# A change to a kernel

A Trainium2 kernel in raw Bass. Each change is traced through the code before it is run; then its result is given, and at the end why.

## The inputs

From the reference program:

~~~python
D_MODEL = 1024
BATCH = 1
SEQ = 512
DEPTH = 4
N_MIXERS = 3
D_FF = 4 * D_MODEL
Q_BLOCK = 128
ROPE_BASE = 10000.0
EPS = 1e-6
NEG_INF = -1e30
MLA_HEADS = 8
MLA_Q_RANK = 256
MLA_KV_RANK = 128
MLA_NOPE = 128
MLA_ROPE = 64
MLA_V = 128
SB_HEADS = 16
SB_HEAD_DIM = D_MODEL // SB_HEADS
RET_HEADS = 4
RET_KEY_DIM = D_MODEL // RET_HEADS
RET_VAL_DIM = 2 * D_MODEL // RET_HEADS
RET_CHUNK = 128
N_MLA_LAYERS = (DEPTH + 2) // 3
N_SB_LAYERS = (DEPTH + 1) // 3
N_RET_LAYERS = DEPTH // 3
DEPTH_2 = 1
HEAD_DIM = 64
ROPE_DIMS = HEAD_DIM // 4
ROPE_THETA = 500000.0
NORM_EPS = 1e-6
NEG_INF_2 = -1e30
NSA_HEADS = 8
NSA_KV_GROUPS = 2
NSA_Q_PER_KV = NSA_HEADS // NSA_KV_GROUPS
CMP_BLOCK = 32
CMP_STRIDE = 16
CMP_HIDDEN = 256
SLC_BLOCK = 64
SLC_TOPN = 16
FORCE_SCORE = 1e3
WIN = 512
NSA_QBLOCK = 64
DIL_PATTERNS = ((128, 1), (512, 4), (2048, 16))
DIL_GROUPS = len(DIL_PATTERNS)
DIL_HEADS_PER_GROUP = 4
DIL_WIDTH = DIL_HEADS_PER_GROUP * HEAD_DIM
DIL_BLOCK = 128
def setup_inputs(seed=0):
    out = dict(first_inputs(seed))
    for name, value in second_inputs(seed + 1).items():
        if name != "x":
            out[name + "_2"] = value
    return out
def setup_inputs(seed=0):
    import zlib
    import numpy as np
    out = dict(_drawn_inputs(seed))
    spreads = {}
    factors = {'mla_q_norm': 4.087,
     'ret_gn_g': 2.841,
     'norm1_g_2': 5.163,
     'nsa_q_norm_2': 8.0,
     'nsa_k_norm_2': 8.0,
     'cmp_pe_k_2': 8.0,
     'cmp_pe_v_2': 7.553,
     'dil_q_norm_2': 8.0,
     'dil_k_norm_2': 8.0,
     'norm2_g_2': 13.544}
    for name, (base, spread) in spreads.items():
        noise = np.random.default_rng([zlib.crc32(name.encode()), seed]).standard_normal(out[name].shape)
        drawn = base * np.exp(spread * noise) if base else spread * noise
        out[name] = __import__('jax').numpy.asarray(drawn.astype(out[name].dtype))
    for name, factor in factors.items():
        out[name] = (out[name] * factor).astype(out[name].dtype)
    return out
~~~

## The kernel

This version passes the check below. Parts that the changes do not touch are left out, as marked.

~~~python
from collections import Counter, namedtuple
from contextlib import ExitStack
import numpy as np
import concourse.bass as bass
from concourse import mybir
T = 512
D = 1024
P = 128
C = D // P
TB = T // P
FF = 4 * D
LAYERS = 4
# ... lines 13 to 15 left out
RING = 4
AHEAD = 2
LIN_BANKS = 4
MLA_H, MLA_NOPE, MLA_ROPE, MLA_V = 8, 128, 64, 128
SB_H, SB_D = 16, 64
# ... lines 21 to 37 left out
SPLIT_AHEAD = 3
GATHERS = 6
ADA_COLS = 1536
# ... lines 41 to 46 stand in the diff
IN_NORM = (6, 7)
KV_NORM = (6, 5)
Q_MEANS = 4
UNITS = 18
STATS = 2 * UNITS
ARENA = 52
MIXERS = ("mla", "sb", "ret", "mla")
# ... lines 54 to 72 left out
PHASE_OFFSET = {"mla": 2 * T, "ret": 2 * T, "peer": 2 * T}
# ... lines 74 to 92 left out
def build(nc, wstream, u_rows, v_rows, ada, ada_first, vecs, mats, phase, x_in, positions, out, stages):
# ... lines 94 to 97 left out
    with ctx:
        def sb(name, shape, dt=f32):
            return ctx.enter_context(nc.sbuf_tensor(name, shape, dt))
        def sem(name):
            return ctx.enter_context(nc.semaphore(name))
# ... lines 103 to 107 left out
        rinv = rows[:, ARENA + C, :]
# ... lines 109 to 114 left out
        ones = lasting[:, T:T + P]
        vec = lasting[:, T + P:T + P + VEC_COLS]
        scalars = sb("scalars", [P, 192])
        cond = scalars[:, 0:C]
        mod = scalars[:, C:7 * C]
        gain = scalars[:, 7 * C:11 * C]
        gates = scalars[:, 11 * C:11 * C + TB * 24].rearrange("p (a n) -> p a n", a=TB)
        same = sb("same", [P, 8 * E2_PART], f16)
        small = sb("small", [P, 32])
# ... lines 124 to 129 stand in the diff
        ident, rot_mla, rot_nsa, window = (mat[:, i, :] for i in range(4))
        flat = arena[:, :, :].rearrange("p c t -> p (c t)")
        h16 = h[:, :, :].bitcast(f16).rearrange("p c (a t) -> p c a t", a=2)
# ... lines 133 to 135 left out
        ada_sum = flat[:, 40 * T:40 * T + 6 * D]
# ... lines 137 to 144 left out
        def v(name, i=0, n=1):
            return vec[:, VEC_AT[name] + i:VEC_AT[name] + i + n]
# ... lines 147 to 153 left out
        s_slot = [sem(f"slot_loaded{i}") for i in range(RING)]
        s_used = sem("slot_used")
        s_tile = sem("tile_done")
        s_evac = sem("tile_read")
# ... lines 158 to 161 left out
        s_whigh = sem("weights_high")
        s_wlow = sem("weights_low")
        s_hhigh = sem("input_high")
        s_hlow = sem("input_low")
# ... lines 166 to 168 left out
        s_sq = sem("squares")
        s_mean = sem("token_means")
        s_mroot = sem("token_roots")
# ... lines 172 to 177 stand in the diff
        s_normed_out = sem("output_normed")
        s_adah = sem("modulation_high")
        s_adal = sem("modulation_low")
        s_adag = sem("modulation_summed")
        s_adax = sem("modulation_taken")
        s_norms = sem("token_norms_spread")
# ... lines 184 to 189 left out
        s_scaled = sem("scaled")
        s_h = sem("h_ready")
        s_x = sem("x_updated")
        s_vd = sem("vector_chain")
# ... lines 194 to 394 left out
        def _(sp):
# ... lines 396 to 399 left out
            def stream(lo, hi, freed=s_used):
                whole = (hi - lo) // RING if lo >= RING else 0
# ... lines 402 to 429 left out
            for n, (kind, layer) in enumerate(stages):
                end = at + slots_of((kind, layer))
# ... lines 432 to 435 left out
                elif kind in PHASE_WIDTHS:
# ... lines 437 to 441 left out
                    lo = PHASE_OFFSET.get(kind, 0)
# ... lines 443 to 462 left out
            for m in range(C):
                sp.wait_ge(s_x, C * (x_updates(stages) - 1) + m + 1)
# ... lines 465 to 467 left out
        def _(pool):
            def weights_low(j, loops=0):
                pool.wait_ge(s_whigh, loops + (j + 1))
                nc.gpsimd.tensor_tensor(halves[:, j % RING, 1, :], ring[:, j % RING, :], halves[:, j % RING, 0, :],
                                        ALU.subtract).then_inc(s_wlow, 1)
# ... lines 473 to 475 left out
            nc.gpsimd.memset(ones[:, :], 1.0).then_inc(s_ones, 1)
            nc.gpsimd.memset(epsb[:, :], EPS).then_inc(s_ones, 1)
# ... lines 478 to 484 stand in the diff
                            weights_low(lo + j, i * RING)
                for n in range(lo + whole * RING, hi):
                    weights_low(n)
            done, end, updates = 0, 0, 0
            for n, stage in enumerate(stages):
# ... lines 490 to 502 stand in the diff
                    for n in range(SB_H // 2 * PAIR):
                        pool.wait_ge(s_logh, n + 1)
                        pair = stick_log16[:, PAIR * (n // PAIR % 2) + n % PAIR]
                        nc.gpsimd.tensor_tensor(pair[:, 1], stick_soft[n % 4], pair[:, 0], ALU.subtract)\
                            .then_inc(s_logl, 1)
# ... lines 508 to 516 stand in the diff
            first = n_slots - slots_of(stages[-1]) + 8 + E2_PART + U1_FIRST
            lows(done, first + SPLIT_AHEAD)
            step = 0
# ... lines 520 to 547 left out
        def _(pe):
            seen = Counter()
            def bank():
                t = seen["tile"]
                if t >= LIN_BANKS:
                    pe.wait_ge(s_evac, t - LIN_BANKS + 1)
                seen["tile"] += 1
                return ps[:, t % LIN_BANKS, :]
            def slot():
                n = seen["slot"]
                pe.wait_ge(s_wlow, n + 1)
                seen["slot"] += 1
                return n % RING
            def wait(s, key, n=0):
                seen[key] += n
                if seen[key]:
                    pe.wait_ge(s, seen[key])
            def sum_squares(squares, stat=None, n=T):
                b = bank()
                for k, sq in enumerate(squares):
                    wait(s_sq, "sq", 1)
# ... lines 569 to 585 stand in the diff
                for k in range(0, C, 2):
                    if k < 4:
                        wait(s_first_pairs, "first_pairs", 1)
                    else:
# ... lines 590 to 599 stand in the diff
                    token_means(h[:, m, :], OUT_NORM[0], False, True)
                    token_norms(OUT_NORM[1])
            def ada_groups(m):
                for g in (2 * m - 2, 2 * m - 1):
                    if g % 2 == 0:
                        wait(s_adal, "adal", 1)
                    if seen["adag"] >= 2:
                        pe.wait_ge(s_adax, seen["adag"] - 1)
                    nc.tensor.matmul(ps[:, 6 + g % 2, :], ones16, ada_high[:, g * T:g * T + T], start=True, stop=False)
# ... lines 609 to 616 stand in the diff
                        mm = split_tile(b, w, slice(k * P, k * P + P), h16[:, k], k == 0, k == C - 1)
                        if k == C - 1:
                            mm.then_inc(s_used, 1)
            def split_tile(out_, buf, slot_cols, act16, first, last):
                high, low = halves[:, buf, 0, slot_cols], halves[:, buf, 1, slot_cols]
                nc.tensor.matmul(out_, high, act16[:, 0, :], start=first, stop=False)
                nc.tensor.matmul(out_, high, act16[:, 1, :], start=False, stop=False)
                return nc.tensor.matmul(out_, low, act16[:, 0, :], start=False, stop=last)
            def split_tokens(out_, buf, slot_cols, act16, toks, first, last):
                high, low = halves[:, buf, 0, slot_cols], halves[:, buf, 1, slot_cols]
                nc.tensor.matmul(out_, act16[:, 0, toks], high, start=first, stop=False)
                nc.tensor.matmul(out_, act16[:, 0, toks], low, start=False, stop=False)
                return nc.tensor.matmul(out_, act16[:, 1, toks], high, start=False, stop=last)
# ... lines 630 to 636 stand in the diff
                            w = slot()
                        mm = split_tile(b, w, slice((k % 8) * P, (k % 8 + 1) * P), a, k == 0, k == len(inputs) - 1)
                        if k % 8 == 7:
                            mm.then_inc(s_used, 1)
                    after(m)
            def linear_tokens(halves_):
                for _ in range(halves_):
                    banks = [bank() for _ in range(TB)]
                    for s in range(4):
                        w = slot()
# ... lines 647 to 787 left out
            def stick_breaking():
# ... lines 789 to 846 left out
                for p in range(SB_H // 2 + 1):
                    last = p == SB_H // 2
# ... lines 849 to 957 left out
            def nsa():
                input_norm(h)
                first = seen["tile"]
                def stat(m):
                    if m in unit_rows:
                        u = unit_rows.index(m)
                        wait(s_sq, "sq", 1)
                        mm = nc.tensor.matmul(ps[0:STATS, 6, :], window[:, STATS - 2 * u:2 * STATS - 2 * u],
                                              y[:, u % 4, :], start=(u == 0), stop=(u == UNITS - 1))
                        if u == UNITS - 1:
                            mm.then_inc(s_stat, 1)
                def turn(u, src, n):
                    if u == 0:
                        pe.wait_ge(s_gains, 4)
                        pe.wait_ge(s_rr, 1)
                        pe.wait_ge(s_evac, first + 20)
# ... lines 974 to 978 left out
                    lo = P * (u % UNITS)
                    nc.tensor.matmul(ps[:, 6 + u % 2, 0:n], spreads[:, lo:lo + P], y[0:STATS, 5, 0:n], start=True, stop=True)\
                        .then_inc(s_spread, 1)
                turns = iter(range(UNITS))
                def some_turns(n):
                    for _ in range(n):
# ... lines 985 to 997 stand in the diff
                        w = slot()
                        for tb in range(TB):
                            for k in range(2):
                                mm = split_tokens(banks[tb], w, slice(k * T, k * T + T), h16[:, 2 * s + k],
# ... lines 1002 to 1011 left out
                wait(s_pe, "pe", 4)
# ... lines 1013 to 1210 left out
        def _(act):
# ... lines 1212 to 1215 left out
            def weights_high(n, loops=0, slots=0):
                at = seen["used"] + n
                act.wait_ge(s_slot[at % RING], loops * (16 * slots // RING) + 16 * (at // RING + 1))
                nc.scalar.activation(ring[:, at % RING, :], ring[:, at % RING, :], ACT.Copy,
                                     scale=W_SCALE).then_inc(s_wscaled, 1)
                act.wait_ge(s_wscaled, loops * slots + (at + 1))
                nc.scalar.activation(halves[:, at % RING, 0, :], ring[:, at % RING, :], ACT.Copy).then_inc(s_whigh, 1)
            def feed(upto):
                while seen["fed"] < min(upto, n_slots):
                    feed_one(seen["fed"])
# ... lines 1226 to 1241 left out
            def weighted(dst, slots=0, scale=1.0, func=ACT.Copy):
                b = tile(slots)
                nc.scalar.activation(dst, b, func, scale=scale / W_SCALE).then_inc(s_evac, 1)
            def copy(dst, slots=0, scale=1.0, func=ACT.Copy, n=T):
                b = tile(slots)
                nc.scalar.activation(dst, b[:, 0:n], func, scale=scale).then_inc(s_evac, 1)
            def square(dst, src):
                nc.scalar.activation(dst, src, ACT.Square).then_inc(s_sq, 1)
                seen["sq"] += 1
            def rms(dst, features, n=T):
                b = tile()
                nc.scalar.activation(dst[:, 0:n], b[:, 0:n], ACT.Sqrt, scale=1.0 / features,
                                     bias=epsb[:, 0:1]).then_inc(s_evac, 1)
            def mean_roots(place):
                seen["mean"] += 1
                act.wait_ge(s_mean, seen["mean"])
                nc.scalar.activation(mean_root, ps[:, place, 0:TB], ACT.Sqrt, scale=1.0 / D,
                                     bias=epsb[:, 0:1]).then_inc(s_mroot, 1)
            def x_square(k, squares, updates):
                if updates:
# ... lines 1262 to 1268 stand in the diff
                for k in range(C):
                    act.wait_ge(s_scaled, seen["scaled"] + k + 1)
                    if shift is not None:
                        nc.scalar.activation(h16[:, k, 0], y[:, k, :], ACT.Identity,
                                             bias=mod[:, shift + k:shift + k + 1]).then_inc(s_hhigh, 1)
                    else:
# ... lines 1275 to 1280 stand in the diff
                nc.scalar.preload_act_table_set("sqrt_and_others")
                for k in range(C):
                    out_tile(k, tile(slots))
                    if late and k == 6:
                        b = tile()
                        nc.scalar.activation(mod[:, 2 * C:6 * C], b[:, 2 * C:6 * C], ACT.Copy).then_inc(s_evac, 1)
                mean_roots(OUT_NORM[0])
# ... lines 1288 to 1292 left out
            def row_blocks(rows, places):
# ... lines 1294 to 1296 left out
                for i in range(len(rows) + lag + 3):
                    if i < len(rows):
# ... lines 1299 to 1302 left out
                        nc.scalar.activation(buf, buf, ACT.Exp, scale=q_neg[:, r.qb:r.qb + 1],
                                             bias=row_bias[:, i % 4:i % 4 + 1],
# ... lines 1305 to 1326 left out
            def mla():
# ... lines 1328 to 1340 left out
                for root, place, features in ((kv_root, KV_NORM[0], 128), (q_root, Q_MEANS, 256)):
                    seen["latmean"] += 1
                    act.wait_ge(s_latmean, seen["latmean"])
                    nc.scalar.activation(root, ps[:, place, 0:TB], ACT.Sqrt, scale=1.0 / features,
                                         bias=eps_weighted[:, 0:1]).then_inc(s_latroot, 1)
                copy(y[:, 3, :])
                trig((1,))
                scale = (MLA_NOPE + MLA_ROPE) ** -0.5
# ... lines 1349 to 1357 left out
                for m in range(8):
# ... lines 1359 to 1365 left out
                    nc.scalar.activation(arena[:, 20 + m, :], ps[:, 4 + m % 4, :], ACT.Identity,
                                         scale=kv_inv[:, m // 2:m // 2 + 1]).then_inc(s_evac, 1)
                feed(seen["used"] + AHEAD)
                row_blocks(mla_rows(), mla_places)
                output(late=seen["x"] == 0)
            def ffn(with_ada):
                split_input(3 * C)
                t0, u0, r0, d0 = seen["tile"], seen["used"], seen["relu"], seen["hid"]
                with act.Fori(0, FF // P // 8) as i:
                    for j in range(8):
                        weights_high(j + AHEAD, i, 8)
                        relu = (rinv, tmp)[j % 2][:, :]
                        if d0 or j >= 2:
                            act.wait_ge(s_hidl, i * 8 + (d0 + j - 1))
                        else:
                            act.wait_ge(s_hidl, i * 8)
                        wait_count(s_used, i * 8 + (u0 + j + 1))
                        nc.scalar.activation(relu, ps[:, (t0 + j) % LIN_BANKS, :], ACT.Relu,
                                             scale=1.0 / W_SCALE).then_inc(s_evac, 1)
                        wait_count(s_evac, i * 8 + (t0 + j + 1))
                        nc.scalar.activation(relu, relu, ACT.Square).then_inc(s_relu, 1)
                        wait_count(s_relu, i * 8 + (r0 + j + 1))
                        nc.scalar.activation(hidden[:, bass.ds(i * 8 + j, 1), 0, :]
                                             .rearrange("p o t -> p (o t)"), relu, ACT.Copy).then_inc(s_hid, 1)
# ... lines 1390 to 1394 left out
                u0 = seen["used"]
                for n in range(FF // P):
# ... lines 1397 to 1403 left out
                    if n % 4 == 3:
                        act.wait_ge(s_used, u0 + n + 1)
# ... lines 1406 to 1410 left out
            def stick_breaking():
# ... lines 1412 to 1432 left out
                for p in range(SB_H // 2 + 1):
                    last = p == SB_H // 2
# ... lines 1435 to 1511 left out
            def nsa():
# ... lines 1513 to 1515 left out
                for m in range(20):
# ... lines 1517 to 1522 left out
                    else:
                        for g in range(NSA_G):
                            for odd in range(2):
                                last = nc.scalar.activation(arena[64 * odd:64 * odd + 64, m, 256 * g:256 * g + 256],
                                                            b[64 * g:64 * g + 64, odd:T:2], ACT.Copy,
                                                            scale=1.0 / W_SCALE)
                        last.then_inc(s_evac, 1)
                def roots(n):
                    seen["stat"] += 1
                    act.wait_ge(s_stat, seen["stat"])
                    nc.scalar.activation(y[0:STATS, 4, 0:n], ps[0:STATS, 6, 0:n], ACT.Sqrt, scale=1.0 / HD,
                                         bias=epsb[0:STATS, 0:1]).then_inc(s_statr, 1)
# ... lines 1535 to 1538 left out
                for kind in range(2):
                    for m in range(2):
# ... lines 1541 to 1544 left out
                        nc.scalar.activation(cmp_h[:, at:at + 2, 0:N_CMP], b, ACT.Gelu_apprx_tanh,
                                             scale=1.0 / W_SCALE).then_inc(s_evac, 1)
# ... lines 1547 to 1702 left out
        def _(dve):
            seen = Counter()
            def link(ins):
                seen["vd"] += 1
                ins.then_inc(s_vd, 1)
                dve.wait_ge(s_vd, seen["vd"])
            def tiles(n):
                seen["tile"] += n
                dve.wait_ge(s_evac, seen["tile"])
            def mul(out_, a, b):
                return nc.vector.tensor_tensor(out_, a, b, ALU.mult)
            def add(out_, a, b):
                return nc.vector.tensor_tensor(out_, a, b, ALU.add)
            def scaled(out_, a, factor, b):
                return nc.vector.scalar_tensor_tensor(out=out_, in0=a, scalar=factor, in1=b, op0=ALU.mult,
                                                      op1=ALU.mult)
            def biased(lo, hi):
                link(add(mod[:, lo:hi], mod[:, lo:hi], v("ada_b", 6 * C * seen["layer"] + lo, hi - lo)))
            def new_gain(n):
                g = v("norm_g", (4 * seen["layer"] + n) * C, C)
                at = 3 * C * (n // 2) + (1 + n % 2) * C
                dst = gain[:, n * C:(n + 1) * C]
                if n % 2:
                    mul(dst, mod[:, at:at + C], g).then_inc(s_vd, 1)
                else:
                    nc.vector.scalar_tensor_tensor(out=dst, in0=mod[:, at:at + C], scalar=1.0, in1=g,
                                                   op0=ALU.add, op1=ALU.mult).then_inc(s_vd, 1)
                seen["vd"] += 1
# ... lines 1731 to 1746 left out
            def ada_third(third, chunks=range(C)):
                for k in chunks:
# ... lines 1749 to 1756 left out
                    if k == 0:
                        nc.vector.tensor_scalar(dst, src, cond[:, 0:1], None, ALU.mult).then_inc(s_adas, 1)
                    else:
                        dve.wait_ge(s_adas, n)
                        nc.vector.scalar_tensor_tensor(out=dst, in0=src, scalar=cond[:, k:k + 1], in1=dst,
                                                       op0=ALU.mult, op1=ALU.add).then_inc(s_adas, 1)
                    seen["ada"] += 1
            def inverse(buf, n=T):
                link(nc.vector.reciprocal(buf[:, 0:n], buf[:, 0:n]))
            def halve(pair, src, done, last_done):
                nc.vector.tensor_copy(pair[:, 0], src).then_inc(done, 1)
                seen["vd"] += 1
                dve.wait_ge(done, seen["vd"])
                nc.vector.tensor_tensor(pair[:, 1], src, pair[:, 0], ALU.subtract).then_inc(last_done, 1)
            def head_low(r, gi):
                dve.wait_ge(s_oh, seen["group"] + 1)
                nc.vector.tensor_tensor(r.dest[:, 1], ps[r.out_lo:r.out_lo + r.out_n, 6 + gi % 2, :], r.dest[:, 0],
                                        ALU.subtract).then_inc(s_o, 1)
                seen["group"] += 1
            def inverse_roots():
                seen["norms"] += 1
                dve.wait_ge(s_mroot, seen["norms"])
                nc.vector.reciprocal(mean_inv, mean_root).then_inc(s_minv, 1)
            def norms(place, begun=False):
                if not begun:
                    inverse_roots()
                dve.wait_ge(s_norms, seen["norms"])
                return ps[:, place, :]
            def square_pairs(squares):
                seen["xsq"] += C
# ... lines 1787 to 1798 stand in the diff
                        scaled(y[:, k, :], x[:, k, :], g, inverse_).then_inc(s_scaled, 1)
                        seen["scaled"] += 1
                    if k:
                        j = k - 1
                        dve.wait_ge(s_scaled, seen["scaled"] - int(k < C))
                        dve.wait_ge(s_hhigh, seen["hhigh"] + k)
                        if shift is None:
                            nc.vector.tensor_tensor(h16[:, j, 1], y[:, j, :], h16[:, j, 0], ALU.subtract)\
                                .then_inc(s_hlow, 1)
                        else:
                            nc.vector.scalar_tensor_tensor(out=h16[:, j, 1], in0=y[:, j, :],
                                                           scalar=mod[:, shift + j:shift + j + 1], in1=h16[:, j, 0],
# ... lines 1811 to 1817 stand in the diff
                    tiles(C)
                    modulation((1, 2))
                    tiles(1)
                else:
                    tiles(C)
                finish(which)
            def output_sum(m):
                if m == 1:
                    seen["osq"] += C
                dve.wait_ge(s_osq, seen["osq"] - C + m + 1)
                if m > 1:
                    dve.wait_ge(s_osum, seen["osum"])
                add(rinv, h[:, 0, :] if m == 1 else rinv, h[:, m, :]).then_inc(s_osum, 1)
                seen["osum"] += 1
            def finish(which):
                inverse_ = norms(OUT_NORM[1])
                for k in range(C):
                    scaled(y[:, k, :], y[:, k, :], gain[:, which * C + k:which * C + k + 1], inverse_)\
                        .then_inc(s_normed_out, 1)
                dve.wait_ge(s_normed_out, seen["out"] + C)
                dve.wait_ge(s_x, seen["out"] + POOL_ADDS)
                for k in range(POOL_ADDS, C):
                    add(x[:, k, :], x[:, k, :], y[:, k, :]).then_inc(s_x, 1)
                seen["out"] += C
# ... lines 1842 to 1864 left out
            def row_blocks(rows, places, between):
# ... lines 1866 to 1869 left out
                for i in range(len(rows) + lag + 4):
                    if i < len(rows):
# ... lines 1872 to 1889 left out
                        nc.vector.tensor_scalar(row_bias[:, i % 4:i % 4 + 1], low, q_inv[:, r.qb:r.qb + 1], None,
                                                ALU.mult).then_inc(s_negmax, 1)
# ... lines 1892 to 1908 left out
            def mla():
                first = seen["mla"] == 0
                for k, name in enumerate(("q_norm", "q_norm", "kv_norm")):
                    own = latent_gains[k]
                    at = v(name, 2 * seen["mla"] + k) if k < 2 else v(name, seen["mla"])
                    last = nc.vector.tensor_scalar(own, at, 1.0 / W_SCALE, None, ALU.mult)
# ... lines 1915 to 1920 stand in the diff
                        dve.wait_ge(s_latgain, seen["mla"] + 1)
                    dve.wait_ge(s_lath, 3 * seen["mla"] + k + 1)
                    nc.vector.scalar_tensor_tensor(out=latent16[:, k, 1], in0=ps[:, (seen["tile"] + k) % LIN_BANKS, :],
                                                   scalar=latent_gains[k], in1=latent16[:, k, 0], op0=ALU.mult,
                                                   op1=ALU.subtract).then_inc(s_evac, 1)
# ... lines 1926 to 1928 left out
                nc.vector.reciprocal(kv_inv, kv_root).then_inc(s_latinv, 1)
# ... lines 1930 to 1941 left out
                nc.vector.tensor_copy(rinv, ps[:, KV_NORM[1], :]).then_inc(s_latcopied, 1)
                dve.wait_ge(s_latcopied, seen["mla"] + 1)
                for m in range(8):
# ... lines 1945 to 1948 left out
                    if m == 0:
                        tiles(6)
                    mul(arena[:, 12 + m, :], ps[:, (seen["tile"] + m) % LIN_BANKS, :], rinv)\
                        .then_inc(s_evac, 1)
                seen["tile"] += 16
                row_blocks(mla_rows(), mla_places,
                           lambda i: ada_third(1, (i // 4,)) if first and i % 4 == 3 else None)
                if seen["mla"] == 0:
                    ada_third(2)
                output(1, late=seen["mla"] == 0)
# ... lines 1959 to 1964 stand in the diff
                        if with_ada:
                            ada_step(i, j, base)
                        dve.wait_ge(s_hid, i * 8 + (d0 + j + 1))
                        chunk = hidden[:, bass.ds(i * 8 + j, 1), :, :].rearrange("p o a t -> p (o a) t")
                        nc.vector.tensor_tensor(chunk[:, 1, :], (rinv, tmp)[j % 2][:, :], chunk[:, 0, :],
                                                ALU.subtract).then_inc(s_hidl, 1)
                if with_ada:
# ... lines 1972 to 1976 left out
                if with_ada:
                    for n in range(ADA_PIECES):
                        piece = slice(n * D, n * D + D)
                        seen["adah"] += 1
# ... lines 1981 to 2001 stand in the diff
                    dve.wait_ge(s_adag, seen["adag"])
                    own = tmp.rearrange("p (a n) -> p a n", n=P)
                    diagonal = ident.rearrange("p (a n) -> p a n", a=1).to_broadcast([P, TB, P])
                    mul(own, ps[:, 6 + g % 2, :].rearrange("p (a n) -> p a n", n=P), diagonal).then_inc(s_adax, 1)
                    dve.wait_ge(s_adax, seen["adag"])
                    link(nc.vector.tensor_reduce(out=mod[:, TB * g:TB * g + TB], in_=own, axis=AX.X, op=ALU.add))
# ... lines 2008 to 2013 stand in the diff
                    nc.vector.tensor_copy(dst, src).then_inc(s_sbc, 1)
                tiles(16 + 8)
# ... lines 2016 to 2029 left out
                for p in range(SB_H // 2 + 1):
                    last = p == SB_H // 2
# ... lines 2032 to 2040 left out
                    if p:
                        dve.wait_ge(s_oh, seen["group"] + 1)
                        nc.vector.tensor_tensor(arena16[:, p - 1, 1], ps[:, 6 + (p - 1) % 2, :], arena16[:, p - 1, 0],
                                                ALU.subtract).then_inc(s_o, 1)
                        seen["group"] += 1
                output(1)
# ... lines 2047 to 2052 stand in the diff
                cos, sin = pc[:, 0:T], pc[:, T:2 * T]
                for hd in range(RET_H):
                    tiles(4)
                    for a in (16, 18):
                        first, second = arena[:, a, :], arena[:, a + 1, :]
                        mul(y[:, 4, :], first, cos).then_inc(s_vd, 1)
                        mul(y[:, 5, :], second, sin).then_inc(s_vd, 1)
                        mul(y[:, 6, :], second, cos).then_inc(s_vd, 1)
                        seen["vd"] += 3
                        link(mul(y[:, 7, :], first, sin))
                        nc.vector.tensor_tensor(first, y[:, 4, :], y[:, 5, :], ALU.subtract).then_inc(s_rot, 1)
                        add(second, y[:, 6, :], y[:, 7, :]).then_inc(s_rot, 1)
# ... lines 2065 to 2067 left out
                    for kb in range(TB):
# ... lines 2069 to 2071 left out
                        mul(arena[:, 28 + kb, 0:w], ps[:, 4 + kb % 2, 0:w], decay[:, 0:w]).then_inc(s_dec, 1)
# ... lines 2073 to 2202 left out
            def experts():
# ... lines 2204 to 2306 left out
                def one_hots(batch, part):
                    j, n = batch // 2, batch % 2
                    b = 2 * BLOCKS * part + batch
                    lo = E2_PART * part
# ... lines 2311 to 2322 left out
                    for a in range(2):
                        last = nc.vector.tensor_tensor(
# ... lines 2325 to 2327 left out
                def gate(j, part):
                    b0 = BLOCKS * part
                    lo = E2_PART * (part % 2)
# ... lines 2331 to 2334 left out
                def low(j, part):
                    b0 = BLOCKS * part
                    lo = E2_PART * (part % 2)
# ... lines 2338 to 2401 left out
                for s in range(E2_PART):
# ... lines 2403 to 2406 left out
                    if s == LAST_STEPS + 1:
                        dve.wait_ge(s_folded, 1)
                        sums = ps[:, 6:6 + C * SPARSE // T, :].rearrange("p b (c t) -> p (b c) t", t=SPARSE)
                        add(x[:, :, 0:SPARSE], x[:, :, 0:SPARSE], sums).then_inc(s_sparse, 1)
                seen["used"] = n_slots
            dve.wait_ge(s_vec, 16)
            if stages[0][1] < LAYERS:
# ... lines 2414 to 2417 left out
                inverse_roots()
                ada_third(0, range(6, C))
                dve.wait_ge(s_const, 32)
                tiles(1)
                modulation((0,))
            for n, (kind, at) in enumerate(stages):
# ... lines 2424 to 2429 stand in the diff
                    mla()
                elif kind == "sb":
                    stick_breaking()
                elif kind == "ret":
                    retention()
                elif kind == "nsa":
# ... lines 2436 to 2450 left out
W_SCALE = 256.0
# ... lines 2452 to 2468 left out
def stage_slots(stage, a):
    kind, layer = stage
# ... lines 2471 to 2506 left out
        both = np.concatenate([up, a["w_up_dil_2"]], 0)
# ... lines 2508 to 2599 left out
~~~

## The check

Each version is built for the chip and then run in the instruction-level simulator with its race detector on. The run must end, and the outputs must be finite and agree with the reference within bounds. A version can fail by a data race, a semaphore race, a deadlock, NaN or inf, wrong values, a read of memory that it has not written, or a refusal by the build. The simulator fills memory that was never written with NaN and refuses most reads of bytes that still belong to an earlier tile.

## Change 1, to the kernel above

~~~diff
--- before.py
+++ after.py
@@ -41,6 +41,8 @@
 ADA_GROUPS = 6 * D // ADA_COLS
 ADA_FIRST = 2 * D
 POOL_ADDS = 4
+GROWN = range(2, 9)
+FIRST = 3
 EARLY_SUMS = C
 ADA_PIECES = 6
 OUT_NORM = (4, 5)
@@ -124,6 +126,9 @@
         mean_root, mean_inv = small[:, 24:24 + TB], small[:, 28:28 + TB]
         epsb = sb("epsb", [P, 1])
         eps_weighted = sb("eps_weighted", [P, 1])
+        seam = sb("seam", [P, 5 * TB + C])
+        x_sum, next_root, next_inv, grown, twice_inv = [seam[:, i * TB:i * TB + TB] for i in range(5)]
+        out_gain = seam[:, 5 * TB:5 * TB + C]
         lat = sb("lat", [P, 6, TB])
         kv_root, q_root, kv_inv, q_inv, q_neg, row_bias = (lat[:, i, :] for i in range(6))
         ps = ctx.enter_context(nc.psum_tensor("ps", [P, 8, T], f32))
@@ -172,6 +177,13 @@
         s_minv = sem("token_inverses")
         s_osq = sem("output_squares")
         s_osum = sem("output_squares_added")
+        s_gsq = sem("output_growth_squares")
+        s_ysum = sem("output_squares_sum")
+        s_csum = sem("growth_squares_sum")
+        s_bsum = sem("growth_products_sum")
+        s_growth = sem("growth_by_token")
+        s_xsum = sem("input_squares_known")
+        s_outgain = sem("output_gains")
         s_xsq = sem("input_squares")
         s_first_pairs = sem("first_squares_paired")
         s_last_pairs = sem("last_squares_paired")
@@ -478,7 +490,7 @@
             nc.gpsimd.memset(eps_weighted[:, :], EPS * W_SCALE ** 2).then_inc(s_ones, 1)
             nc.gpsimd.memset(ones16, 1.0).then_inc(s_ones, 1)
             def lows(lo, hi):
-                whole = (hi - lo) // RING
+                whole = max(hi - lo, 0) // RING
                 if whole:
                     with pool.Fori(0, whole) as i:
                         for j in range(RING):
@@ -490,13 +502,13 @@
                 if n:
                     lows(done, end + AHEAD)
                 squares = y if stage[0] == "peer" else h
-                for k in (0, 2):
-                    pool.wait_ge(s_xsq, C * n + k + 2)
+                for k in (0, 2) if n not in GROWN else ():
+                    pool.wait_ge(s_xsq, C * (n - len(GROWN) if n > 1 else n) + k + 2)
                     nc.gpsimd.tensor_tensor(squares[:, k, :], squares[:, k, :], squares[:, k + 1, :],
                                             ALU.add).then_inc(s_first_pairs, 1)
                 if n == 0:
                     lows(0, AHEAD)
-                done = end + AHEAD
+                done = max(done, end + AHEAD)
                 if stage[0] == "sb":
                     lows(done, end + 24 + AHEAD)
                     done = end + 24 + AHEAD
@@ -508,9 +520,10 @@
                 end += slots_of(stage)
                 if stage[0] in ("nsa", "peer"):
                     continue
-                lows(done, end + AHEAD)
-                done = end + AHEAD
-                for k in range(POOL_ADDS):
+                ahead = FIRST if n + 1 in GROWN else AHEAD
+                lows(done, end + ahead)
+                done = end + ahead
+                for k in range(C if n else POOL_ADDS):
                     pool.wait_ge(s_normed_out, C * updates + k + 1)
                     nc.gpsimd.tensor_tensor(x[:, k, :], x[:, k, :], y[:, k, :], ALU.add).then_inc(s_x, 1)
                 updates += 1
@@ -569,17 +582,17 @@
                     mm = nc.tensor.matmul(b[:, 0:n], ones[:, :] if stat is None else stat, sq,
                                           start=(k == 0), stop=(k == len(squares) - 1))
                 mm.then_inc(s_tile, 1)
-            def token_means(squares, place, first, last, done=s_mean):
+            def token_means(squares, place, first, last, done=s_mean, at=0):
                 for tb in range(TB):
-                    mm = nc.tensor.matmul(ps[:, place, tb:tb + 1], squares[:, tb * P:tb * P + P], ones[:, 0:1],
+                    mm = nc.tensor.matmul(ps[:, place, at + tb:at + tb + 1], squares[:, tb * P:tb * P + P], ones[:, 0:1],
                                           start=(first and tb == 0), stop=last, skip_group_check=True)
                 if last:
                     mm.then_inc(done, 1)
-            def token_norms(place):
+            def token_norms(place, inverse=mean_inv):
                 seen["minv"] += 1
                 pe.wait_ge(s_minv, seen["minv"])
                 for tb in range(TB):
-                    mm = nc.tensor.matmul(ps[:, place, tb * P:tb * P + P], mean_inv[:, tb:tb + 1].to_broadcast([P, P]),
+                    mm = nc.tensor.matmul(ps[:, place, tb * P:tb * P + P], inverse[:, tb:tb + 1].to_broadcast([P, P]),
                                           ident, start=True, stop=True)
                 mm.then_inc(s_norms, 1)
             def input_means(squares, place):
@@ -590,10 +603,21 @@
                         wait(s_last_pairs, "last_pairs", 1)
                     token_means(squares[:, k, :], place, k == 0, k == C - 2)
             def input_norm(squares, places=IN_NORM):
+                if seen["x"] // C in GROWN:
+                    token_norms(places[1], next_inv)
+                    return
                 input_means(squares, places[0])
                 token_norms(places[1])
             def output_norm(m):
-                if m == C - 1:
+                if m == C - 1 and seen["x"]:
+                    wait(s_ysum, "ysum", 1)
+                    token_means(rinv, OUT_NORM[0], True, True)
+                    wait(s_csum, "csum", 1)
+                    token_means(h[:, 6, :], IN_NORM[0], True, True, s_growth)
+                    wait(s_bsum, "bsum", 1)
+                    token_means(h[:, 7, :], IN_NORM[0], True, True, s_growth, TB)
+                    token_norms(OUT_NORM[1])
+                elif m == C - 1:
                     wait(s_osum, "osum", C - 2)
                     token_means(rinv, OUT_NORM[0], True, False)
                     wait(s_osq, "osq", C)
@@ -609,8 +633,10 @@
                     nc.tensor.matmul(ps[:, 6 + g % 2, :], ones16, ada_low[:, g * T:g * T + T], start=False, stop=True)\
                         .then_inc(s_adag, 1)
                     seen["adag"] += 1
+            def begun_tiles():
+                return FIRST if seen["x"] // C in GROWN else 2
             def first_tiles():
-                banks, places = [bank(), bank()], [slot(), slot()]
+                banks, places = [bank() for _ in range(begun_tiles())], [slot() for _ in range(begun_tiles())]
                 for k in range(C):
                     wait(s_hlow, "hlow", 1)
                     for b, w in zip(banks, places):
@@ -630,7 +656,7 @@
             def linear(inputs, tiles, ready=False, after=lambda m: None, begun=0):
                 if ready:
                     first_tiles()
-                for m in range(2 if ready else begun, tiles):
+                for m in range(begun_tiles() if ready else begun, tiles):
                     b = bank()
                     for k, a in enumerate(inputs):
                         if k % 8 == 0:
@@ -985,13 +1011,14 @@
                         u = next(turns)
                         turn(u, arena[:, unit_rows[u], :], T)
                 first_tiles()
-                for m in range(2, 20):
+                for m in range(begun_tiles(), 20):
                     b = bank()
                     w = slot()
                     for k in range(C):
                         mm = split_tile(b, w, slice(k * P, k * P + P), h16[:, k], k == 0, k == C - 1)
                     mm.then_inc(s_used, 1)
-                    stat(m - 2)
+                    for earlier in range(0 if m == begun_tiles() else m - 2, m - 1):
+                        stat(earlier)
                 def tokens(after):
                     banks = [bank() for _ in range(TB)]
                     for s in range(4):
@@ -1262,7 +1289,13 @@
                     act.wait_ge(s_x, updates - C + k + 1)
                 nc.scalar.activation(squares[:, k, :], x[:, k, :], ACT.Square).then_inc(s_xsq, 1)
             def split_input(shift, squares=h, place=IN_NORM[0], first=0, begun=False):
-                if not begun:
+                if seen["x"] // C in GROWN:
+                    feed(seen["used"] + FIRST)
+                    seen["xsum"] += 1
+                    act.wait_ge(s_xsum, seen["xsum"])
+                    nc.scalar.activation(next_root, x_sum, ACT.Sqrt, scale=1.0 / D, bias=epsb[:, 0:1])\
+                        .then_inc(s_mroot, 1)
+                elif not begun:
                     for k in range(first, C):
                         x_square(k, squares, seen["x"])
                     mean_roots(place)
@@ -1275,6 +1308,20 @@
                         nc.scalar.activation(h16[:, k, 0], y[:, k, :], ACT.Copy).then_inc(s_hhigh, 1)
                 seen["scaled"] += C
             def out_tile(k, b):
+                if seen["x"]:
+                    if k == 0:
+                        seen["outgain"] += 1
+                        act.wait_ge(s_outgain, seen["outgain"])
+                    if k >= 2:
+                        act.wait_ge(s_osum, seen["osum"] + max(k - 2, 1))
+                    nc.scalar.activation(h[:, k % 2, :], b, ACT.Square, scale=1.0 / W_SCALE).then_inc(s_osq, 1)
+                    nc.scalar.activation(h[:, 2 + k % 2, :], b, ACT.Square, scale=out_gain[:, k:k + 1]).then_inc(s_gsq, 1)
+                    nc.scalar.activation(y[:, k, :], b, ACT.Copy, scale=1.0 / W_SCALE).then_inc(s_evac, 1)
+                    if k == C - 1:
+                        seen["osum"] += C - 2
+                    return
+                if k == C - 1:
+                    seen["osum"] += C - 2
                 nc.scalar.activation(h[:, k, :], b, ACT.Square, scale=1.0 / W_SCALE).then_inc(s_osq, 1)
                 nc.scalar.activation(y[:, k, :], b, ACT.Copy, scale=1.0 / W_SCALE).then_inc(s_evac, 1)
             def output(slots=1, late=False):
@@ -1787,12 +1834,51 @@
                 for k in (4, 6):
                     dve.wait_ge(s_xsq, seen["xsq"] - C + k + 2)
                     add(squares[:, k, :], squares[:, k, :], squares[:, k + 1, :]).then_inc(s_last_pairs, 1)
+            def split_grown(which, shift):
+                normed, next_ = ps[:, OUT_NORM[1], :], ps[:, IN_NORM[1], :]
+                dve.wait_ge(s_norms, seen["norms"] - 1)
+                for k in range(C + 3):
+                    if k < C:
+                        at = seen["out_gain"] * C + k
+                        scaled(y[:, k, :], y[:, k, :], gain[:, at:at + 1], normed).then_inc(s_normed_out, 1)
+                    if 2 <= k < C + 2:
+                        j = k - 2
+                        if j == 0:
+                            dve.wait_ge(s_norms, seen["norms"])
+                        dve.wait_ge(s_x, seen["out"] + j + 1)
+                        g = gain[:, which * C + j:which * C + j + 1] if isinstance(which, int) else v(which, j)
+                        scaled(y[:, j, :], x[:, j, :], g, next_).then_inc(s_scaled, 1)
+                        seen["scaled"] += 1
+                    if k >= 3:
+                        j = k - 3
+                        dve.wait_ge(s_scaled, seen["scaled"] - int(k < C + 2))
+                        dve.wait_ge(s_hhigh, seen["hhigh"] + j + 1)
+                        if shift is None:
+                            nc.vector.tensor_tensor(h16[:, j, 1], y[:, j, :], h16[:, j, 0], ALU.subtract)\
+                                .then_inc(s_hlow, 1)
+                        else:
+                            nc.vector.scalar_tensor_tensor(out=h16[:, j, 1], in0=y[:, j, :],
+                                                           scalar=mod[:, shift + j:shift + j + 1], in1=h16[:, j, 0],
+                                                           op0=ALU.add, op1=ALU.subtract).then_inc(s_hlow, 1)
+                seen["out"] += C
+                seen["hhigh"] += C
+                dve.wait_ge(s_hlow, seen["hhigh"])
+                if seen["late_gain"]:
+                    seen["late_gain"] = 0
+                    new_gain(3)
+                    dve.wait_ge(s_vd, seen["vd"])
+                    seen["layer"] += 1
             def split_input(which, shift=None, place=IN_NORM[1], squares=h, begun=False):
+                if seen["stage"] in GROWN:
+                    split_grown(which, shift)
+                    return
                 if not begun:
                     square_pairs(squares)
                 if seen["out"]:
                     dve.wait_ge(s_x, seen["out"])
                 inverse_ = norms(place, begun)
+                if seen["out"] == C:
+                    link(nc.vector.tensor_copy(x_sum, ps[:, IN_NORM[0], 0:TB]))
                 for k in range(C + 1):
                     if k < C:
                         g = gain[:, which * C + k:which * C + k + 1] if isinstance(which, int) else v(which, k)
@@ -1811,7 +1897,57 @@
                                                            op0=ALU.add, op1=ALU.subtract).then_inc(s_hlow, 1)
                 seen["hhigh"] += C
                 dve.wait_ge(s_hlow, seen["hhigh"])
+            def out_gains(which):
+                nc.vector.tensor_scalar(out_gain, gain[:, which * C:which * C + C], 1.0 / W_SCALE, None, ALU.mult)\
+                    .then_inc(s_outgain, 1)
+            def out_sums(m, which):
+                dve.wait_ge(s_gsq, seen["gsq"] + m + 1)
+                if m == 1:
+                    add(rinv, h[:, 0, :], h[:, 1, :])
+                    add(h[:, 6, :], h[:, 2, :], h[:, 3, :]).then_inc(s_osum, 1)
+                elif m > 1:
+                    dve.wait_ge(s_osum, seen["osum"] + m - 1)
+                    first = add(rinv, rinv, h[:, m % 2, :])
+                    second = add(h[:, 6, :], h[:, 6, :], h[:, 2 + m % 2, :])
+                    if m == C - 1:
+                        first.then_inc(s_ysum, 1)
+                        second.then_inc(s_csum, 1)
+                    else:
+                        second.then_inc(s_osum, 1)
+                dve.wait_ge(s_evac, seen["tile"] + m + 1)
+                g = gain[:, which * C + m:which * C + m + 1]
+                link(nc.vector.scalar_tensor_tensor(out=h[:, 7 if m == 0 else 5, :], in0=y[:, m, :], scalar=g,
+                                                    in1=x[:, m, :], op0=ALU.mult, op1=ALU.mult))
+                if m == C - 1:
+                    add(h[:, 7, :], h[:, 7, :], h[:, 5, :]).then_inc(s_bsum, 1)
+                elif m:
+                    link(add(h[:, 7, :], h[:, 7, :], h[:, 5, :]))
+            def grow(which):
+                seen["gsq"] += C
+                seen["osum"] += C - 2
+                seen["growth"] += 2
+                seen["out_gain"] = which
+                inverse_roots()
+                dve.wait_ge(s_minv, seen["norms"])
+                link(nc.vector.tensor_scalar(twice_inv, mean_inv, 2.0, None, ALU.mult))
+                dve.wait_ge(s_growth, seen["growth"] - 1)
+                link(mul(grown, ps[:, IN_NORM[0], 0:TB], mean_inv))
+                link(mul(grown, grown, mean_inv))
+                link(add(x_sum, x_sum, grown))
+                dve.wait_ge(s_growth, seen["growth"])
+                link(mul(grown, ps[:, IN_NORM[0], TB:2 * TB], twice_inv))
+                link(add(x_sum, x_sum, grown))
+                nc.vector.tensor_scalar(x_sum, x_sum, 0.0, None, ALU.max).then_inc(s_xsum, 1)
+                seen["norms"] += 1
+                dve.wait_ge(s_mroot, seen["norms"])
+                nc.vector.reciprocal(next_inv, next_root).then_inc(s_minv, 1)
             def output(which, late=False):
+                if seen["stage"]:
+                    for m in range(C):
+                        out_sums(m, which)
+                    seen["tile"] += C
+                    grow(which)
+                    return
                 for m in range(1, C - 1):
                     output_sum(m)
                 if late:
@@ -1915,6 +2051,8 @@
                     if k == 2:
                         last.then_inc(s_latgain, 1)
                 split_input(0, 0, begun=first)
+                if not first:
+                    out_gains(1)
                 angles(v("inv_mla"), (0,))
                 for k in range(3):
                     if k == 0:
@@ -1959,6 +2097,7 @@
                 seen["mla"] += 1
             def ffn(with_ada):
                 split_input(2, 3 * C)
+                out_gains(3)
                 d0, base = seen["hid"], seen["ada"]
                 with dve.Fori(0, FF // P // 8) as i:
                     for j in range(8):
@@ -1981,21 +2120,19 @@
                         dve.wait_ge(s_adah, seen["adah"])
                         nc.vector.tensor_tensor(ada_low[:, piece], ada_sum[:, piece], ada_high[:, piece],
                                                 ALU.subtract).then_inc(s_adal, 1)
-                for m in range(1, C - 1):
-                    output_sum(m)
-                    if with_ada:
+                for m in range(C - 1):
+                    out_sums(m, 3)
+                    if with_ada and m:
                         ada_groups(m)
                 if with_ada:
                     biased(0, 6 * C)
                     for n in range(3):
                         new_gain(n)
                     dve.wait_ge(s_vd, seen["vd"])
-                tiles(C)
-                finish(3)
-                if with_ada:
-                    new_gain(3)
-                    dve.wait_ge(s_vd, seen["vd"])
-                    seen["layer"] += 1
+                out_sums(C - 1, 3)
+                seen["tile"] += C
+                grow(3)
+                seen["late_gain"] = int(with_ada)
             def ada_groups(m):
                 for g in (2 * m - 2, 2 * m - 1):
                     seen["adag"] += 1
@@ -2008,6 +2145,7 @@
             def stick_breaking():
                 base = seen["used"]
                 split_input(0, 0)
+                out_gains(1)
                 dve.wait_ge(s_phase, seen["phase"])
                 for dst, src in ((suffix16, const("sb", "suffix")), (minus16, const("sb", "minus_ones")),
                                  (fill16, const("sb", "fill_future")), (ident16, ident)):
@@ -2047,6 +2185,7 @@
             def retention():
                 base = seen["used"]
                 split_input(0, 0)
+                out_gains(1)
                 angles(v("inv_ret"))
                 seen["trig"] += 2
                 dve.wait_ge(s_trig, seen["trig"])
@@ -2424,6 +2563,7 @@
                 if kind in PHASE_WIDTHS:
                     seen["phase"] += 32 if kind in ("mla", "ret") else 16
                 seen["used"] = sum(slots_of(s) for s in stages[:n])
+                seen["stage"] = n
                 if kind == "ffn":
                     ffn(next_layer(at))
                 elif kind == "mla":
~~~

### Trace

1. The diff, in order.
 - Constants: GROWN = 2..8, FIRST = 3.
 - New SBUF tile `seam` [128, 28] fp32: x_sum, next_root, next_inv, grown, twice_inv, out_gain.
 - Seven new semaphores: s_gsq, s_ysum, s_csum, s_bsum, s_growth, s_xsum, s_outgain.
 - Pool: pair sums skipped for grown stages, `done` becomes a max, FIRST lows before a grown stage, C adds to x after stage 0.
 - PE: token_means column offset, token_norms source, input_norm shortcut, three-part output_norm, three first tiles, nsa stat catch-up.
 - ACT: split_input feeds FIRST slots and takes a root of x_sum. out_tile squares into h[0..3].
 - DVE: split_grown, out_gains, out_sums, grow, output, the ffn tail, `seen["stage"]`.

2. `seam`: 5*4+8 = 28 columns, 112 bytes per partition. x_sum is written by `link(nc.vector.tensor_copy(x_sum, ps[:, IN_NORM[0], 0:TB]))` when `seen["out"] == C`, which is stage 1, before the grow of stage 1. out_gain is written by `out_gains`, and ACT waits on s_outgain at k = 0. Both have writers before their first read.

3. Does the s_osum ring of two h buffers hold? DVE increments at m = 1..6, six times, which is C-2. ACT at k waits for base + max(k-2, 1). At k = 2, h[0] was read by the m = 1 add, and the wait is base+1. At k = 4, h[0] was read at m = 2, and the wait is base+2. At k = 7, h[1] was read at m = 5, and the wait is base+5. The unsignalled rinv add stands in front of the signalled h[6] add on a queue the Trainium skill's tensor-engine page calls strict FIFO, and the next trip waits on the later one's increment. ACT adds C-2 once per stage, and DVE does so in grow. Closed.

4. s_xsq: stages 0, 1 and 9 square x. Pool waits from C*0, C*1 and C*(9-7) = C*2. Closed by `C * (n - len(GROWN) if n > 1 else n)`.

5. s_mroot and s_minv: each grow makes two, the output root then next_root. DVE raises `seen["norms"]` in inverse_roots and again in grow. Grows run in stages 1..7 and grown inputs in 2..8, so they pair. split_grown waits `seen["norms"] - 1` for the output norms and `seen["norms"]` for the input ones, which is the PE order of issue. Closed.

6. s_x: stage 0 gives 4 from Pool and 4 from DVE; stages 1 to 7 give 8 each from Pool. split_grown issues y[k] at trip k and overwrites y[j] at trip j+2 after `dve.wait_ge(s_x, seen["out"] + j + 1)`. That Pool add read y[j], so the overwrite is ordered. Closed.

7. PE tests `seen["x"] // C`. The lines that raise this key on PE are left out, so nothing rests on it here. On ACT the key is visible in `act.wait_ge(s_x, updates - C + k + 1)` with `seen["x"]` passed as updates. It counts C per update.

8. Pool weight lows around stage 3, an ffn. After stage 2, the loop `for n in range(SB_H // 2 * PAIR)` has left `n` at 39, so `ahead = AHEAD` and lows run to base3+2, with base3 the first slot of stage 3. At n = 3, `lows(done, end + AHEAD)` has hi = lo. `max(hi - lo, 0) // RING` is 0 and the tail range is empty. `done` stays base3+2. Pool converts each slot once. Closed on Pool.

9. ACT weight highs around the same stage. Does every consumer after split_input start from slot 3? In `split_input`, 3 in GROWN leads to `feed(seen["used"] + FIRST)`, and feed runs `while seen["fed"] < min(upto, n_slots)`. Slots base3, base3+1 and base3+2 are fed by then. The ffn follows with `split_input(3 * C)`, then `u0 = seen["used"]`, then a Fori whose first line per trip is `weights_high(j + AHEAD, i, 8)`. That line is in no hunk. weights_high does not consult `seen["fed"]`.

10. By hand, i = 0, j = 0: at = base3 + 2, a slot already converted by the feed. At j = 1: base3+3, new. Middle, i = 1, j = 4: base3+14. Last, i = 3, j = 7: base3+33. Only base3+2 is repeated. In stage 1, not grown, the feed stops at AHEAD = 2 and j + AHEAD = 2 is the first new slot, which is why AHEAD fits there.

11. What does the repeat do? `act.wait_ge(s_slot[at % RING], ...)` is already met. The first activation rewrites ring[at % 4] in place, times 256 a second time. Its next wait is `act.wait_ge(s_wscaled, loops * slots + (at + 1))`, but s_wscaled reached at+1 when the feed did this slot. The wait does not hold for the new scaling, so the second activation reads ring bytes while the first may still be writing them. The VectorE page of the Trainium skill warns that a same-engine read after write needs a semaphore, and names a ScalarE case too.

12. Other readers. `nc.scalar.activation(halves[:, at % RING, 0, :], ...)` rewrites the high half of slot base3+2. Pool's weights_low reads that half and the ring slot after only `pool.wait_ge(s_whigh, loops + (j + 1))`, met by the first conversion. PE multiplies from the half after `pe.wait_ge(s_wlow, n + 1)`, also met. Nothing printed makes ACT wait for s_wlow of this slot or s_used before the repeat. The s_used wait comes after weights_high in trip j = 0.

13. Each later count in this loop is one ahead. s_whigh passes base3+4 on the repeat's successors one conversion early, so Pool's wait for slot base3+3 is met by the repeat of base3+2. Pool may then read a half not yet written for that slot. s_wscaled also stays one ahead in this loop, so every later pair of the loop on ACT reads its ring slot unordered with the scaling. No wait becomes unreachable, since the surplus only releases early; that speaks against a deadlock.

14. Could it be only wrong values? A doubly scaled slot would give those too (a factor 256 in one tile). The race detector is on, though, and the unordered pair on ring[at % 4] is met as the loop runs, long before the output is compared. Semaphore race: s_whigh and s_wscaled have one incrementing engine in order, so the increments themselves are ordered; the memory accesses are not.

15. Remaining places: operands of out_sums are all SBUF, and out_gain is a [P, 1] scale. In grow, each multiply has one PSUM input. Bank IN_NORM[0] columns 4..7 start without clearing through `start=(first and tb == 0)` with first True, so the second group clears the bank's bits but not the data of columns 0..3, already finished. Closed.

16. Weighing: the hidden stages may hold more, but the printed ffn loop already repeats slot base3+2 at the first grown ffn. The forecast is a data race on the weight ring and halves, with ACT's scaling write against its own read or Pool's read as the first pair reported. Wrong values would follow if the detector missed it.

Verdict before the run: it fails with a data race (chance of passing: 10 in 100).

### Result

The version failed with a data race.

~~~text
PsumBankConflict: PSUM bank conflict (core 0): DVE READ(ps) and the earlier PE WRITE(ps) both use PSUM bank 6, partitions 0-31, and nothing orders them: the earlier instruction is PE instruction #2325 and engine DVE is only synchronized with PE instructions through #2321.
Prior Instruction I-5560 :  PE Matmult out=[dt.float32@ps_set+3079:[[4096, 128], [1, 1]]] in=[dt.float32@lasting_set+512:[[1051, 128], [1, 1]], dt.float32@h_set+3968:[[4096, 128], [1, 128]]] start_tensor_calc=False stop_tensor_calc=True tile_size=(128, 128) tile_position=(0, 0)  update:S[growth_by_token]++1
Current Instruction I-32014 : DVE TensorTensor wait:S[growth_by_token]>=1 out=[dt.float32@seam_set+12:[[28, 128], [1, 4]]] in=[dt.float32@ps_set+3072:[[4096, 128], [1, 4]], dt.float32@small_set+28:[[32, 128], [1, 4]]] op=AluOpType.mult  update:S[vector_chain]++1
~~~

## Trying a fix

DVE's multiply reads `ps[:, IN_NORM[0], 0:TB]` in bank 6 after `s_growth` >= 1. The named PE write, #2325, goes to offset 3079, which is 3072 + 7: the last column of the second growth group, at columns 4 to 7. The added `dve.wait_ge(s_growth, seen["growth"] - 1)` covers only the first group, through #2321. Disjoint columns of one bank still conflict. The repair can put both groups before the first bank read; waiting for 2 there keeps one bank and cannot block, since `s_bsum` and the output `s_minv` are raised earlier. Separately, steps 9 to 13 hold: a grown ffn feeds FIRST slots, then repeats slot base+2 through `j + AHEAD`. Its loop must start at FIRST; `seen["fed"]` is pinned because its left-out update is likely relative to `used` or to itself.

~~~diff
--- before.py
+++ after.py
@@ -1419,7 +1419,8 @@
                 split_input(3 * C)
                 t0, u0, r0, d0 = seen["tile"], seen["used"], seen["relu"], seen["hid"]
+                ahead = FIRST if seen["x"] // C in GROWN else AHEAD
                 with act.Fori(0, FF // P // 8) as i:
                     for j in range(8):
-                        weights_high(j + AHEAD, i, 8)
+                        weights_high(j + ahead, i, 8)
                         relu = (rinv, tmp)[j % 2][:, :]
                         if d0 or j >= 2:
@@ -1441,4 +1442,5 @@
                 seen["fed"] += FF // P
                 u0 = seen["used"]
+                seen["fed"] = u0 + ahead
                 for n in range(FF // P):
                     feed(u0 + n + 1 + AHEAD)
@@ -1931,5 +1933,5 @@
                 dve.wait_ge(s_minv, seen["norms"])
                 link(nc.vector.tensor_scalar(twice_inv, mean_inv, 2.0, None, ALU.mult))
-                dve.wait_ge(s_growth, seen["growth"] - 1)
+                dve.wait_ge(s_growth, seen["growth"])
                 link(mul(grown, ps[:, IN_NORM[0], 0:TB], mean_inv))
                 link(mul(grown, grown, mean_inv))
~~~

Both PE groups end before DVE touches bank 6, and no PE write there follows until later stages. In a grown ffn, trip j now converts slot base+j+3, whose ring place held slot base+j-1; the previous trip's `s_used` wait covers it. The counts then match Pool's. The remaining risk is in left-out feeding code of the second ffn half and in the grown stages that the first failure kept from running. Chance of passing: 66 in 100.

The patched version passed the check.

The run confirms that DVE's bank 6 read, placed after both growth groups, passes the race detector; the patched version was not run on a chip. The patch cures the fault. It gives up the overlap of the second group with the first two multiplies and the first addition to `x_sum` that follow this wait in `grow`. No run tested the two weight-ring hunks alone, so neither is proven, and the `seen["fed"]` line rests on a guess at left-out lines.

## Why change 1 failed

The Trainium skill's PSUM page decides the case: guard by bank × quadrant, not by address. Before the change the token sums of an input norm in bank 6 were one group: its `s_mean` came after the group's last matmul, and ACT read only after that count.

By that page, a PE write that meets a VectorE read in one bank × quadrant raises `PSUM_COLLISION`, and the read mostly returns wrong data. A chip is harmed whenever the two overlap; how often is not run.

The trace in hindsight. The outcome was reached by a wrong cause: steps 9 to 14 blame the weight ring. Step 15 decided the miss. It examined bank 6 and wrote "already finished. Closed.", but tested only the data of columns 0..3, not whether DVE's read of them could meet PE's writes to columns 4..7. Two smaller statements of step 15 are also false: columns 4..7 do not "start without clearing", since `start` is True at `tb == 0` and clears the bank's bits, and not each multiply in `grow` has a PSUM input, since `mul(grown, grown, mean_inv)` has none. Step 16's "as the first pair reported" is false: the pair reported was in bank 6, at the first grow in stage 1, before the grown ffn of stage 3.

The second fault, `weights_high(j + AHEAD, i, 8)` repeating slot base3+2, follows from the printed lines. The patched version does not have it, since its loop starts at `FIRST` in a grown ffn. Its own failure is not run.

To carry over. When two matmul groups write one PSUM bank and quadrant and another engine reads the first group's columns, check that the read is ordered against the second group too: either the read waits for it, or it waits for the read. Disjoint columns do not separate the accesses.
